# A change to a kernel

A Trainium2 kernel in raw Bass. Each change is traced through the code before it is run; then its result is given, and at the end why.

## The inputs

From the reference program:

~~~python
D_MODEL = 1024
BATCH = 1
SEQ = 512
DEPTH = 2
CHUNK = 64
Q_BLOCK = 128
N_MEM = 256
EPS = 1e-6
DA_HEADS = 4
DA_DIM = 64
DA_VDIM = 2 * DA_DIM
SB_HEADS = 4
SB_DIM = 64
MLA_HEADS = 4
MLA_NOPE = 64
MLA_ROPE = 32
MLA_V = 64
MLA_Q_RANK = 256
MLA_KV_RANK = 128
ROPE_THETA = 10000.0
NUM_BUCKETS = 32
MAX_DISTANCE = 128
MEM_HEADS = 4
MEM_DIM = 64
D_FF = 4 * D_MODEL
MIX_WIDTH = DA_HEADS * DA_VDIM + SB_HEADS * SB_DIM + MLA_HEADS * MLA_V
IN_SIZES = (DA_HEADS * 2 * DA_DIM, DA_HEADS * 2 * DA_DIM, DA_HEADS * DA_VDIM,
            SB_HEADS * SB_DIM, SB_HEADS * SB_DIM, SB_HEADS * SB_DIM,
            MLA_Q_RANK, MLA_KV_RANK, MLA_ROPE)
IN_COLS = sum(IN_SIZES)
HEAD_DIM = 64
N_MIXERS = 2
A_Q_HEADS = 16
A_KV_HEADS = 4
A_HALF_WINDOW = 128
B_GROUPS = ((128, 1), (512, 4), (2048, 16))
B_Q_HEADS = 8
B_KV_HEADS = 2
D_FF_2 = -(-8 * D_MODEL // (3 * 256)) * 256
A_QKV = (A_Q_HEADS + 2 * A_KV_HEADS) * HEAD_DIM
A_OUT = A_Q_HEADS * HEAD_DIM
N_B_LAYERS = DEPTH // 2
def setup_inputs(seed=0):
    out = dict(first_inputs(seed))
    for name, value in second_inputs(seed + 1).items():
        if name != "x":
            out[name + "_2"] = value
    return out
def setup_inputs(seed=0):
    import zlib
    import numpy as np
    out = dict(_drawn_inputs(seed))
    spreads = {}
    factors = {'mix_norm_g': 3.663,
     'da_q_norm_g': 8.0,
     'da_k_norm_g': 8.0,
     'da_subln_g': 8.0,
     'sb_out_g': 7.999,
     'mla_cq_norm_g': 8.0,
     'mla_ckv_norm_g': 6.316,
     'mla_q_norm_g': 8.0,
     'mla_k_norm_g': 8.0,
     'mla_out_g': 8.0,
     'memx_norm_g': 8.0,
     'mem_norm_g': 8.0,
     'mem_q_norm_g': 8.0,
     'mem_k_norm_g': 8.0,
     'ffn_norm_g': 3.57,
     'norm_mix_2': 6.577,
     'norm_ffn_2': 3.848,
     'a_sink_2': 8.0}
    for name, (base, spread) in spreads.items():
        noise = np.random.default_rng([zlib.crc32(name.encode()), seed]).standard_normal(out[name].shape)
        drawn = base * np.exp(spread * noise) if base else spread * noise
        out[name] = jnp.asarray(drawn.astype(out[name].dtype))
    for name, factor in factors.items():
        out[name] = (out[name] * factor).astype(out[name].dtype)
    return out
~~~

## The kernel

This version passes the check below. Parts that the changes do not touch are left out, as marked.

~~~python
import math
from contextlib import ExitStack
import numpy as np
import concourse.bass as bass
from concourse import mybir
F32 = mybir.dt.float32
F32R = mybir.dt.float32r
ACT = mybir.ActivationFunctionType
ALU = mybir.AluOpType
AX = mybir.AxisListType
P = 128
D = 1024
S = 512
# ... lines 14 to 167 left out
        self.panels_begun = sem("panels_begun")
# ... lines 169 to 176 left out
        self.g_evac = sem("g_evac")
# ... lines 178 to 298 left out
class HeadNorm:
    def __init__(self, sem, kind, turn):
# ... lines 301 to 304 left out
        self.qk = sem(kind + "_qk")
class Attention(HeadNorm):
    def __init__(self, sem, kind, turn=None, split=True):
# ... lines 308 to 311 left out
        if kind != "da":
# ... lines 313 to 324 left out
def build(nc, t, out):
    with ExitStack() as ctx:
# ... lines 327 to 373 left out
        PS = ctx.enter_context(nc.psum_tensor("PS", [P, 8, S], F32))
# ... lines 375 to 379 left out
        da = Attention(sem, "da", 0, split=False)
# ... lines 381 to 465 left out
        WIN_PAIRS = A_Q // 2 * QT
# ... lines 467 to 473 left out
        DIL_PAIRS = B_Q // 2 * DIL
# ... lines 475 to 490 left out
        DIL_STEPS = [0, 9, 18, 27, 34, 40, 46, 52, 58, 64, 70, 76, 80, 85, 90, 94, 96]
# ... lines 492 to 725 left out
        def _(pe):
# ... lines 727 to 913 left out
            for L in range(LAYERS):
# ... lines 915 to 952 left out
                head_sums(da, L * 8, 0, 1)
# ... lines 954 to 960 left out
                head_sums(da, L * 8, 1, 1)
                values(0, 1)
                pe.wait_ge(s.hri, L + 1)
                head_spread(da, 0, range(4, 8))
                begin(pb + (PN_IN + 5))
                values(1, 0)
                pe.wait_ge(da.qk, L * 8 + 4)
                head_spread(da, 1, range(4, 8))
# ... lines 969 to 976 left out
                            bank = PS[:, 6 + x % 2, :]
                            pe.wait_ge(s.g_evac, g + 12 + x + 3)
                            for k in range(KT):
                                col = k * width + c0
                                ins = mm(bank, WL[b][:, col:col + m], Hh[:, k, :], start=k == 0, stop=False)
                                if c0 == 0 and k == 0:
                                    ins.then_inc(s.panels_begun, 1)
                                mm(bank, WH[b][:, col:col + m], Hl[:, k, :], start=False, stop=False)
                                ins = mm(bank, WH[b][:, col:col + m], Hh[:, k, :], start=False, stop=k == KT - 1)
                                if k == KT - 1:
                                    ins.then_inc(s.g_tile, 1)
                                yield
                            x += 1
                    begin(pb + (PN_IN + 10))
                    for i in range(QT):
                        bank = PS[:, 6 + i // 2, i % 2 * 256:i % 2 * 256 + 256]
                        if i % 2 == 0:
                            pe.wait_ge(s.g_evac, g + 20 + i // 2 + 3)
                        for k in range(KT):
                            hi, lo, c = plain_tokens(Hh, k, i), plain_tokens(Hl, k, i), slice(k * 256, k * 256 + 256)
                            ins = mm(bank, lo, WH[0][:, c], start=k == 0, stop=False)
                            if i == 0 and k == 0:
                                ins.then_inc(s.panels_begun, 1)
                            mm(bank, hi, WL[0][:, c], start=False, stop=False)
                            ins = mm(bank, hi, WH[0][:, c], start=False, stop=k == KT - 1)
                            if i % 2 == 1 and k == KT - 1:
                                ins.then_inc(s.g_tile, 1)
                            yield
                def scores(u):
                    h, i = divmod(u, QT)
                    n = causal(i)
                    if u == 0:
                        pe.wait_ge(da.qk, L * 8 + 8)
                        pe.wait_ge(s.g_evac, BANKS + g + 12)
                    if u >= 2:
                        pe.wait_ge(da.dg, L * 16 + u - 1)
                    for m in range(2):
                        r = slice(HD * m, HD * m + HD)
                        mm(PS[:, 2 * m + u % 2, 0:n], PROJ[r, h, P * i:P * i + P], PROJ[r, DA_HEADS + h, 0:n],
                           start=True, stop=True).then_inc(da.s, 1)
                def pt(u):
                    i = u % QT
                    pe.wait_ge(da.dg, L * 16 + u + 1)
                    if u:
                        pe.wait_ge(da.pc, L * 16 + u)
                    for c in range(i + 1):
                        p0 = S * (u % SLOTS) + c * P
                        ins = pe.transpose(PS[:, 4, c * P:c * P + P], ATT[:, p0:p0 + P], ident)
                    ins.then_inc(da.pt, 1)
                def pv(u):
                    h, i = divmod(u, QT)
                    pe.wait_ge(da.pc, L * 16 + (u + 1))
                    if i == 0 and h:
                        pe.wait_ge(da.y, L * DA_HEADS + h)
                    for c in range(i + 1):
                        ins = mm(PS[:, 5, P * i:P * i + P], dav[:, c, h * P:h * P + P], PTS[:, u % 2, c * P:c * P + P],
                                 start=c == 0, stop=c == i)
                    if i == QT - 1:
                        ins.then_inc(da.o, 1)
                b = (pb + PN_UQ) % 2
                fb, tn, gu = L * F_LAYER, L * 5, gb + G_UQ
                def token_sums(n, bank, parts, more=False):
                    for x, (sel, sq) in enumerate(parts):
                        pe.wait_ge(mix.sq, L * 13 + TN_SQ[n] + min(x + 1, TN_SQ[n + 1] - TN_SQ[n]))
                        for c in range(QT):
                            ins = mm(PS[32 * c:32 * c + 32, bank, 0:P], sel, sq[:, P * c:P * c + P], start=x == 0, stop=x == len(parts) - 1 and not more)
                    return ins
                def up(n, ks, hi, lo, col):
                    bank = PS[:, n % BANKS, :]
                    pe.wait_ge(s.g_evac, gu + n + 1)
                    for k in range(ks):
                        c = slice(col + 384 * k, col + 384 * k + P)
                        ins = mm(bank, WL[b][:, c], hi(k), start=k == 0, stop=False)
                        if n == 0 and k == 0:
                            ins.then_inc(s.panels_begun, 1)
                        mm(bank, WH[b][:, c], lo(k), start=False, stop=False)
                        ins = mm(bank, WH[b][:, c], hi(k), start=False, stop=k == ks - 1)
                    ins.then_inc(s.g_tile, 1)
                def up_query(x):
                    up(x, 2, lambda k: PROJR[:, 12 + k, :], lambda k: cq_lo[:, k, :], P * x)
# ... lines 1057 to 1066 stand in the diff
                        begin(pb + PN_UQ)
                    if u >= n_units:
                        up_query(u - n_units)
                    for x in steps[len(steps) // 2:]:
                        next(dense)
                    if u >= 2:
                        pv(u - 2)
                up_query(2)
                token_sums(TN_YA, 4, [(sums_lhs(x, True), sq_ya[x]) for x in range(4)]).then_inc(mix.ss, 1)
                pe.drain().then_inc(s.left_pe, 1)
                enter(pe, st + 2)
                emptied = lambda n: fb + BANKS + n + 1
                def feed(n):
                    pe.wait_ge(s.f_evac, fb + n + (4 if n == 22 else 3))
                    return PS[:, fed_bank(n), :]
                def token_spread(bank, n, row, wide=HD):
                    for c in range(QT):
                        for x in range(P // wide):
                            a = 32 * c + row + x
                            ins = mm(bank[wide * x:wide * x + wide, P * c:P * c + P], ident[:, a:a + 1].to_broadcast([P, wide]), roots(n),
                                     start=True, stop=True)
                    ins.then_inc(s.f_tile, 1)
                for c in range(QT):
                    ins = mm(PS[:, 5, c:c + 1], sq_kv[:, P * c:P * c + P], ones[:, 0:1], start=True, stop=True)
                ins.then_inc(mix.kv_ss, 1)
                pe.wait_ge(mix.kv_r, L + 1)
                bank = feed(0)
                for c in range(QT):
                    ins = mm(bank[:, P * c:P * c + P], kv_root[:, c:c + 1].to_broadcast([P, P]), ident, start=True, stop=True)
                ins.then_inc(s.f_tile, 1)
                pe.wait_ge(mix.r, tn + TN_YA + 1)
                for x in range(2):
                    token_spread(feed(1 + x), TN_YA, 2 * x, P)
                pe.wait_ge(s.f_evac, emptied(0))
                for tp in range(2):
                    up(3 + tp, 1, lambda k: Hh[:, 4, :], lambda k: Hl[:, 4, :], 768 + P * tp)
                token_spread(feed(3), TN_YA, 4, P)
                for j in range(2):
                    pe.wait_ge(s.g_evac, gu + BANKS)
                    fill_s((5 + j) % BANKS, (2 * j, 2 * j + 1), 256, [0],
                           lambda W, k: W[b][:, 1024:1280],
                           lambda k: 4, plain_tokens, False)
                token_spread(feed(4), TN_YA, 6, P)
                def sb_scores(tp):
                    it = L * 2 + tp
                    order = (0, 2), (1, 0), (0, 0), (1, 1), (0, 1), (1, 2), (0, 3), (1, 3)
                    for x, (hh, j) in enumerate(order):
                        r = slice(HD * hh, HD * hh + HD)
                        if x == 5:
                            pe.wait_ge(mix.z2, it + 1)
                        ins = mm(ZP(hh, j), PROJ[r, 10 + tp, P * j:P * j + P], PROJ[r, 8 + tp, P * j:S], start=x < 5, stop=False,
                                 skip_group_check=True)
                        if x == 0:
                            ins.then_inc(mix.z2, 1)
                    for hh, j in order:
                        ins = mm(ZP(hh, j)[:, 0:P], ident_r, sbneg_r, start=False, stop=False, skip_group_check=True)
                    ins.then_inc(mix.z, 1)
                def sb_rest(tp, hh):
                    it = L * 2 + tp
                    pe.wait_ge(mix.sp, it * 8 + hh + 1)
                    for j in (0, 1, 3):
                        mm(ZP(hh, j), ntri, SP(hh, j), start=False, stop=j == QT - 1, skip_group_check=True)
                    if hh:
                        pe.wait_ge(mix.a, it * 2 + 1)
                    else:
                        pe.wait_ge(mix.sp, it * 8 + 2)
                    mm(ZP(hh, 2), ntri, SP(hh, 2), start=False, stop=False, skip_group_check=True)
                    mm(ZP(hh, 2)[:, P:2 * P], nones, SP(hh, 3), start=False, stop=True, skip_group_check=True)
                    for j in range(2):
                        mm(ZP(hh, j)[:, P:2 * P], nones, SP(hh, j + 1)[:, 0:P], start=False, stop=False, skip_group_check=True)
                    last, *both = sb_later(hh)
                    pe.wait_ge(mix.sp, it * 8 + 3 + 3 * hh)
                    mm(ZP(hh, 1)[:, 2 * P:3 * P], nones, last, start=False, stop=True, skip_group_check=True)
                    for x in range(2):
                        pe.wait_ge(mix.sp, it * 8 + 4 + 3 * hh + x)
                        ins = mm(ZP(hh, 0)[:, P * (x + 2):P * (x + 3)], nones, both[x], start=False, stop=x == 1, skip_group_check=True)
                    ins.then_inc(mix.rs, 1)
                def sb_values(tp):
                    it = L * 2 + tp
                    pe.wait_ge(mix.a, it * 2 + 2)
# ... lines 1147 to 1172 left out
                def out(n):
                    for _ in range(n):
                        next(outs)
# ... lines 1176 to 1556 left out
            for p in range(WIN_PAIRS + 3):
                steps = [queries if x < 48 else outputs for x in win_steps(p)] if p < WIN_PAIRS else []
                if p < WIN_PAIRS:
                    scores(p)
                if steps:
                    next(steps[0])
                if 2 <= p < WIN_PAIRS + 2:
                    pt(p - 2)
                for x in steps[1:]:
                    next(x)
# ... lines 1567 to 1689 left out
            def pt(p, between):
                for c in range(3):
                    if c == 2:
                        for _ in range(between):
                            next(dense)
# ... lines 1695 to 1722 left out
            dense = dense_steps()
            for p in range(DIL_PAIRS + 3):
                steps = DIL_STEPS[p + 1] - DIL_STEPS[p] if p < DIL_PAIRS else 0
                if p < DIL_PAIRS:
                    scores(p)
                inner = min(steps, 1) if p >= 2 else 0
                for x in range(steps // 2):
                    next(dense)
                if 2 <= p < DIL_PAIRS + 2:
                    pt(p - 2, inner)
                for x in range(steps // 2 + inner, steps):
                    next(dense)
# ... lines 1735 to 1795 left out
        def _(act):
# ... lines 1797 to 1912 left out
            for L in range(LAYERS):
# ... lines 1914 to 1931 left out
                for x in range(8):
                    copy_fill(PROJ[:, x, :], x % BANKS, g + x)
                    act.wait_ge(s.g_evac, BANKS + g + x + 1)
                    head_square(da, L * 8, x, PROJ[:, x, :])
                head_roots(da, L, 8)
# ... lines 1937 to 1960 left out
                for u in range(n_units + 2):
                    if u == n_units + 1:
                        root_next()
                    if u < n_units:
                        n = causal(u % QT)
                        y, z = ATT[:, S * (u % SLOTS):S * (u % SLOTS) + n], PS[:, 2 + u % 2, 0:n]
                        for m in range(2):
                            act.wait_ge(da.m, L * 32 + (2 * u + m + 1))
                            f(z if m else y, z if m else y, ACT.Exp, scale=-1.0, bias=nmx(u % 2, 2)[:, m:m + 1],
                              accum_out=lsum(u % 2, 2)[:, m:m + 1]).then_inc(da.e, 1)
                    if u >= 2:
                        n = causal((u - 2) % QT)
                        act.wait_ge(da.pt, L * 16 + (u - 1))
                        f(PTS[:, u % 2, 0:n], PS[:, 4, 0:n], ACT.Copy).then_inc(da.pc, 1)
                    for x in da_dense(u) if u < n_units else ():
                        take_dense(x)
                    if u >= 5 and u % QT == 1:
                        h = u // QT - 1
                        act.wait_ge(da.o, L * DA_HEADS + (h + 1))
                        square(sq_ya[h], PS[:, 5, :])
                        f(PROJ[:, h, :], PS[:, 5, :], ACT.Copy).then_inc(da.y, 1)
# ... lines 1982 to 2236 left out
        def _(dve):
# ... lines 2238 to 2290 left out
            def pair_norms(a, stage, tiles, src, gain, bank=lambda x: x):
                roots_inverse(a, stage)
                for x in range(tiles):
                    y = src(x)
                    v.wait_ge(a.bc, stage * tiles + (x + 1))
                    v.scalar_tensor_tensor(y, y, gain(x), PS[0:y.shape[0], bank(x), 0:y.shape[1]], ALU.mult, ALU.mult).then_inc(a.qk, 1)
# ... lines 2297 to 2342 left out
            for L in range(LAYERS):
# ... lines 2344 to 2362 left out
                pair_norms(da, L, 8, lambda x: PROJ[:, x, :], lambda x: PC[:, K_DAK if x >= 4 else K_DAQ, L, :], lambda x: 4 + x % 4)
                n_units = DA_HEADS * QT
                for u in range(n_units + 1):
                    if u < n_units:
                        h, n = u // QT, causal(u % QT)
                        y, z = ATT[:, S * (u % SLOTS):S * (u % SLOTS) + n], PS[:, 2 + u % 2, 0:n]
                        for m in range(2):
                            v.wait_ge(da.s, L * 32 + 2 * u + m + 1)
                            v.tensor_tensor_reduce(z if m else y, z if m else PS[:, u % 2, 0:n], DB[:, h * 2 + m, S - n:S], -1.0, 3e38,
                                                   ALU.add, ALU.min, nmx(u % 2, 2)[:, m:m + 1]).then_inc(da.m, 1)
                    if u >= 1:
# ... lines 2374 to 2376 left out
                        v.wait_ge(da.e, L * 32 + 2 * u)
                        v.reciprocal(rsum(o, 2), lsum(o, 2)).then_inc(da.r, 1)
                        v.wait_ge(da.r, at + 1)
                        v.tensor_scalar(r1, r1, NLAM[:, L, :], None, ALU.mult).then_inc(da.r, 1)
                        v.tensor_scalar(y, y, r0, None, ALU.mult).then_inc(da.r, 1)
                        v.wait_ge(da.r, at + 3)
                        v.scalar_tensor_tensor(y, z, r1, y, ALU.mult, ALU.add).then_inc(da.dg, 1)
# ... lines 2384 to 2726 left out
~~~

## The check

Each version is built for the chip and then run in the instruction-level simulator with its race detector on. The run must end, and the outputs must be finite and agree with the reference within bounds. A version can fail by a data race, a semaphore race, a deadlock, NaN or inf, wrong values, a read of memory that it has not written, or a refusal by the build. The simulator fills memory that was never written with NaN and refuses most reads of bytes that still belong to an earlier tile.

## Change 1, to the kernel above

~~~diff
--- before.py
+++ after.py
@@ -1057,10 +1057,14 @@
                 dense, n_units = dense_steps(), DA_HEADS * QT
                 for u in range(n_units + 2):
                     steps = da_steps(u) if u < n_units else ()
+                    if u == 0:
+                        for x in steps[:len(steps) // 2]:
+                            next(dense)
                     if u < n_units:
                         scores(u)
-                    for x in steps[:len(steps) // 2]:
-                        next(dense)
+                    if u:
+                        for x in steps[:len(steps) // 2]:
+                            next(dense)
                     if u >= 2:
                         pt(u - 2)
                     if u == n_units:
~~~

### Trace

1. There is one hunk, in the PE loop over `n_units + 2`.
   - For `u == 0`, the first half of `steps` (the `next(dense)` calls) now comes before `scores(0)`.
   - For `u > 0` the order is unchanged.
   - Touched, among others: PSUM bank 6 (dense), banks 0 and 2 (scores), semaphores `g_evac`, `panels_begun`, `da.qk`, `da.s`, and panels `WL[b]`, `WH[b]`, `Hh`, `Hl`.

2. Waits that used to precede the first dense matmul. `scores(0)` begins with `pe.wait_ge(da.qk, L * 8 + 8)` and `pe.wait_ge(s.g_evac, BANKS + g + 12)`. PE runs its stream in order, so both waits covered every dense step. Now the generator's own `g_evac` wait stands before the first dense steps, without those two: `pe.wait_ge(s.g_evac, g + 12 + x + 3)`, which for x=0 is g+15.

3. What does g+15 mean? ACT waits `BANKS + g + x + 1` after evacuating tile x, so n evacuated tiles give BANKS+g+n. Dense tile x is tile 12+x, and it alternates over two banks, so it needs tile 10+x emptied, a count of BANKS+g+11+x. Equating this with g+15+x gives BANKS=4, which agrees with `up` waiting `gu + n + 1` for bank `n % BANKS`. At x=0 the wait therefore says that 11 fill tiles have been evacuated. It counts fill tiles, not head-norm spreads.

4. Who used bank 6 last? DVE's `pair_norms(da, L, 8, ..., lambda x: 4 + x % 4)` reads `PS[0:..., bank(x), 0:...]`.
   - x=0..3 read banks 4, 5, 6, 7; x=4..7 read banks 4, 5, 6, 7 again.
   - PE fills the second set with `head_spread(da, 1, range(4, 8))`, behind `pe.wait_ge(da.qk, L * 8 + 4)`. That wait covers only the first four DVE reads.
   - The read of bank 6 at x=6 brings `da.qk` to L*8+7, and the read of bank 7 at x=7 brings it to L*8+8.

5. Hand run for L=0.
   - PE sees qk>=4 and issues spreads 4..7; DVE waits `a.bc` for each and multiplies in turn.
   - PE later pulls the dense generator: `bank = PS[:, 6 + x % 2, :]` is bank 6, and the first matmul has `start=k == 0`, thus True.
   - Nothing printed requires qk>=7 here. DVE may still be at x=4, with the bank 6 spread unread.
   - The matmul overwrites the full bank, all 128 partitions. The Trainium skill's PSUM page says that a TensorE write and a VectorE access on one bank and quadrant at once collide, and that the hardware does not arbitrate.

6. Does the evacuation wait close it indirectly? It could if DVE emptied value tiles after its norms, but the printed DVE code goes from `pair_norms` straight to the unit loop, whose first wait is `da.s`, which only scores raise. DVE work before `pair_norms` says nothing about x=6. ACT's evacuation of tiles 8..11 is in left-out lines. Of the values, `values(0, 1)` and `values(1, 0)` are issued before the second spread, so evacuating these has no printed need of the later norms. No printed line orders the read at x=6 before g+15.

7. Could the moved half be empty? `da_steps` is left out. The dense work is 8 tiles of 8 yields plus 4 token blocks of 8 yields, 96 in all, over 16 units: about 6 per unit, so about 3 are moved. The first `next` already issues three matmuls into bank 6. Only a `steps` list shorter than two at u=0 would avoid it, and the average speaks against that.

8. Deadlock? The first dense step needs 11 tiles evacuated and its panels loaded. Those tiles were issued before, and their evacuation needs nothing from `scores(0)` in the printed lines. The `panels_begun` increment is merely earlier, and PE's dense order stays the same, so panel counts keep their sequence. No cycle appears.

9. Other trips. At u=1 and u=5 the order is scores, then the first half, as before, and the qk wait has already passed. At u=16 and u=17, `steps` is empty. Scores at u=0 write banks 0 and 2, and the g_evac wait for 12 tiles still precedes them. Dense reads of `Hh` and `Hl` need the same data as the fills already issued.

10. Weighing. The unordered pair is DVE's `scalar_tensor_tensor` read of bank 6 at x=6 and PE's first dense matmul into bank 6. Wrong values could follow, but the race detector meets the unordered accesses first. The doubt left is an unseen wait in the left-out lines. The forecast is a data race on PSUM bank 6.

Verdict before the run: it fails with a data race (chance of passing: 8 in 100).

### Result

The version failed with a data race.

~~~text
PsumBankConflict: PSUM bank conflict (core 0): PE WRITE(PS) and the earlier DVE READ(PS) both use PSUM bank 6, partitions 0-31, and nothing orders them: the earlier instruction is DVE instruction #85 and engine PE is only synchronized with DVE instructions through #82.
Prior Instruction I-16976 : DVE TensorScalarPtr wait:S[da_bc]>=7 out=[dt.float32@PROJ_set+3072:[[9216, 128], [1, 512]]] in=[dt.float32@PROJ_set+3072:[[9216, 128], [1, 512]], dt.float32@PC_set+2:[[28, 128], [1, 1]], dt.float32@PS_set+3072:[[4096, 128], [1, 512]]] op0=AluOpType.mult reverse0=False op1=AluOpType.mult reverse1=False apply_transpose=False is_tensor_scalar_addr=False is_scalar_tensor_tensor=True is_tensor_tensor_scan=False negate_second_output=False  update:S[da_qk]++1
Current Instruction I-2749 :  PE Matmult wait:S[g_evac]>=18 out=[dt.float32@PS_set+3072:[[4096, 128], [1, 512]]] in=[dt.float32r@Hh_set:[[4096, 128], [1, 512]], dt.float32r@WL0_set:[[2048, 128], [1, 128]]] start_tensor_calc=True stop_tensor_calc=False tile_size=(128, 128) tile_position=(0, 0)  update:S[panels_begun]++1
~~~

## Trying a fix

Step 4 names the pair, and step 5 its order. The DVE instruction is #85, x=6 (da_bc>=7); PE knows DVE only through #82, x=3. Bank 6 needs da.qk at L * 8 + 7, bank 7 needs L * 8 + 8; the generator covers both wherever its steps are drawn.

~~~diff
--- before.py
+++ after.py
@@ -976,4 +976,6 @@
                         for c0, m in tiles:
                             bank = PS[:, 6 + x % 2, :]
+                            if x < 2:
+                                pe.wait_ge(da.qk, L * 8 + 7 + x)
                             pe.wait_ge(s.g_evac, g + 12 + x + 3)
                             for k in range(KT):
~~~

Each of the two banks is first written by a dense tile only after DVE's last norm read of it. DVE needs nothing from the dense steps to reach those counts, since all spreads are issued earlier, so no deadlock is expected. The later increment follows the counted ones on DVE. What remains is a second hazard behind the first: the earlier evacuation wait, now met before the count of 12 tiles, or a bank use in left-out lines. Chance of passing: 85 in 100.

The patched version passed the check.

The patched version passed, in the simulator and not on a chip. It cures the fault: each of the first two dense tiles waits for the norm read of its own bank. The `if x < 2` takes `x` to start at 0, which rests on left-out lines. All the moved steps stay ahead of `scores(0)`; those of tile 0 give up only overlap with the norm reads through x=6. How many steps are moved rests on `da_steps`, which is left out. The bank 7 wait was not tested alone, and adds nothing if tile 1 begins after `scores(0)`.

## Why change 1 failed

A PSUM bank may be rewritten by PE only after the other engine's last read of it; by the Trainium skill's PSUM page, TensorE and VectorE must be kept apart per bank and quadrant. Before the change, `pe.wait_ge(da.qk, L * 8 + 8)` in `scores(0)` gave that order to every dense step.

The hazard is real on a chip. Nothing arbitrates a TensorE write against a VectorE read of one bank and quadrant. A matmul that lands before the read also destroys the spread. How often the timing allows it was not run.

The trace in hindsight. The forecast of a data race on bank 6 was right, and steps 4 and 5 decided it. Step 3's "it needs tile 10+x emptied" fits two-bank reuse from x=2; at x=0 it gives only a count. Its g+15 agrees with the message's wait if g is 3, a value not printed. Steps 6 and 7 leaned on left-out lines. The result settles both doubts: no unseen wait orders the pair, and the moved half was not empty. Step 8's absence of a deadlock is borne out by the patched version, which keeps the moved steps ahead of `scores(0)` and ran to its end.

To carry over. When PE work is moved ahead of a block that begins with waits, list those waits and check, for each PSUM bank the moved work writes, that an earlier wait covers the other engine's last access to that bank. An evacuation count does not stand in for a count of norm reads unless something orders those reads before the evacuations counted.
